# A change to a kernel

A Trainium2 kernel in Tile for eight cores. Each change is traced through the code before it is run; then its result is given, and at the end why.

## The inputs

From the reference program:

~~~python
D_MODEL = 2048
BATCH = 1
SEQ = 1024
DEPTH = 1
N_MIXERS = 2
EPS = 1e-6
CONV_WIDTH = 3
CONV_DIM = D_MODEL
GLA_HEADS = 4
GLA_KEY_DIM = D_MODEL // 2
GLA_VAL_DIM = D_MODEL
GLA_HEAD_K = GLA_KEY_DIM // GLA_HEADS
GLA_HEAD_V = GLA_VAL_DIM // GLA_HEADS
GLA_GATE_RANK = 16
GATE_LOGIT_NORMALIZER = 16.0
GLA_CHUNK = 64
GLA_IN_DIM = 2 * GLA_KEY_DIM + 2 * GLA_VAL_DIM + GLA_GATE_RANK
kernel_name = "hybrid_shortconv_gla_interleaved"
_drawn_inputs = setup_float32
def setup_float32(seed: int = 0) -> dict:
    key = jax.random.key(0)
    ks = jax.random.split(key, 16)
    nrm = lambda k, shape, s: jax.random.normal(k, shape, jnp.float32) * s
    return {
        "x": nrm(ks[0], (BATCH, SEQ, D_MODEL), 1.0),
        "norm0_w": 1.0 + nrm(ks[1], (D_MODEL,), 0.02),
        "conv0_w_in": nrm(ks[2], (D_MODEL, 4 * CONV_DIM), D_MODEL ** -0.5),
        "conv0_w_conv": nrm(ks[3], (CONV_DIM, CONV_WIDTH), CONV_WIDTH ** -0.5),
        "conv0_w_out": nrm(ks[4], (CONV_DIM, D_MODEL), CONV_DIM ** -0.5),
        "norm1_w": 1.0 + nrm(ks[5], (D_MODEL,), 0.02),
        "gla1_w_in": nrm(ks[6], (D_MODEL, GLA_IN_DIM), D_MODEL ** -0.5),
        "gla1_w_gk2": nrm(ks[7], (GLA_GATE_RANK, GLA_KEY_DIM), GLA_GATE_RANK ** -0.5),
        "gla1_b_gk2": nrm(ks[8], (GLA_KEY_DIM,), 0.01),
        "gla1_gn_w": 1.0 + nrm(ks[9], (GLA_HEAD_V,), 0.02),
        "gla1_w_out": nrm(ks[10], (GLA_VAL_DIM, D_MODEL), GLA_VAL_DIM ** -0.5),
        "norm_f_w": 1.0 + nrm(ks[11], (D_MODEL,), 0.02),
    }
def setup_float32(seed=0):
    import zlib
    import numpy as np
    out = dict(_drawn_inputs(seed))
    spreads = {}
    factors = {}
    for name, (base, spread) in spreads.items():
        noise = np.random.default_rng([zlib.crc32(name.encode()), seed]).standard_normal(out[name].shape)
        drawn = base * np.exp(spread * noise) if base else spread * noise
        out[name] = __import__('jax').numpy.asarray(drawn.astype(out[name].dtype))
    for name, factor in factors.items():
        out[name] = (out[name] * factor).astype(out[name].dtype)
    return out
def setup_inputs():
    return {k: jnp.asarray(v).astype(jnp.bfloat16) for k, v in setup_float32(0).items()}
~~~

## The kernel

This version passes the check below.

~~~python
import concourse.bass as bass
from concourse import mybir
from concourse.masks import make_identity
from concourse.libnrt import (
    PhysicalAddress,
    get_dma_mask_from_physical,
    logical_to_physical_core_id,
)
F32 = mybir.dt.float32
BF16 = mybir.dt.bfloat16
ACT = mybir.ActivationFunctionType
ALU = mybir.AluOpType
AX = mybir.AxisListType
ENG = mybir.EngineType
R = 8
T = 1024
D = 2048
P = 128
KT = D // P
HT = 512
QT = 256
CW = D // R
PARTS = (1, 1, 1, 1, 1, 1, 1, 2)
EPS = 1e-6
RG = [list(range(8))]
ORDER = (1, 2, 3, 0)
K_OUTER = 12
def input_shard_spec():
    eight = ("core_a", "core_b", "hbm")
    return {"conv0_w_out": (None, eight), "conv0_w_conv": (eight, None)}
def kernel(tc, ins, outs):
    nc = tc.nc
    with tc.manual_schedule(engines={ENG.PE, ENG.DVE, ENG.Activation, ENG.Pool, ENG.SP}):
        _body(tc, nc, ins, outs)
def _body(tc, nc, ins, outs):
    x = ins["x"][0]
    w_in = ins["conv0_w_in"]
    w_out = ins["conv0_w_out"]
    w_conv = ins["conv0_w_conv"]
    n0 = ins["norm0_w"]
    nf = ins["norm_f_w"]
    out = outs[0][0]
    pid = nc.gpsimd.partition_id()
    with (
        tc.sbuf_pool(name="big", bufs=1) as big,
        tc.sbuf_pool(name="wk", bufs=2) as wk,
        tc.sbuf_pool(name="wo", bufs=3) as wob,
        tc.psum_pool(name="ps", bufs=8) as ps,
    ):
        n0_t = wob.tile([1, D], BF16, name="ob")
        n0_f = big.tile([P, KT], F32, name="n0_f")
        wc_t = big.tile([P, 2, 3], BF16, name="wc_t")
        wc_f = big.tile([P, 2, 3], F32, name="wc_f")
        nf_b = big.tile([P, CW], BF16, name="nf_b")
        xT = [big.tile([P, KT, HT], BF16, name=f"xT{h}") for h in range(2)]
        wt = big.tile([P, KT, 4, CW], BF16, name="wt")
        wo = big.tile([P, KT, CW], BF16, name="wo")
        x_own = big.tile([P, T // P, CW], BF16, name="x_own")
        ones = big.tile([P, P], F32, name="ones")
        ident = big.tile([P, P], BF16, name="ident")
        warm = wk.tile([P, HT], BF16, name="warm")
        diag = big.tile([P, P], F32, name="diag")
        r_own = big.tile([P, P], F32, name="r_own")
        xo = wob.tile([P, D], BF16, name="ob")
        one = big.tile([1, 1], BF16, name="one")
        eps_t = big.tile([P, 1], F32, name="eps_t")
        tiny = big.tile([P, 1], F32, name="tiny")
        mhalf = big.tile([P, 1], F32, name="mhalf")
        PIECES = {"A": (0, HT, (0, 1)), "B1": (HT, QT, (0, 1)), "B2a": (HT + QT, QT, (0,)), "B2b": (HT + QT, P, (1,)), "B2c": (HT + QT + P, P, (1,))}
        y = {n: big.tile([P, len(c), t], BF16, name=f"y{n}") for n, (_, t, c) in PIECES.items()}
        ya = {n: big.tile([P, R, len(c), t], BF16, name=f"ya{n}") for n, (_, t, c) in PIECES.items()}
        NT = T // P
        fin = [big.tile([P, R, n, CW // n + 2], BF16, name=f"fin{t}") for t, n in enumerate(PARTS)]
        cu = [big.tile([P, 2 + T], F32, name=f"cu{c}") for c in range(2)]
        r_b = big.tile([P, R, P], F32, name="r_b")
        r2_b = big.tile([P, T], F32, name="r2_b")
        r_f = r_b[:].rearrange("p r f -> p (r f)")
        def new():
            return ps.tile([P, HT], F32, name="mm")
        nc.vector.memset(warm[:], 0.0)
        nc.vector.memset(one[:], 1.0)
        nc.vector.memset(eps_t[:], EPS)
        nc.vector.memset(mhalf[:], -0.5)
        nc.vector.memset(ones[:], 1.0)
        for c in range(2):
            nc.vector.memset(cu[c][:, 0:2], 0.0)
        w_g = w_in.rearrange("k (g c) -> k g c", g=4)
        def load_w(eng, p, j):
            eng.dma_start(
                out=wt[:, j, :, :], in_=w_g[j * P : (j + 1) * P, :, bass.ds(p * CW, CW)]
            )
        def load_x(h, k, n):
            nc.sync.dma_start_transpose(
                out=xT[h][:, k : k + n, :], in_=x[h * HT : (h + 1) * HT, k * P : (k + n) * P]
            )
        nc.sync.dma_start(out=n0_t[:], in_=n0[:].unsqueeze(0))
        pid_act = nc.scalar.partition_id()
        for gs in (slice(1, 3), slice(0, 4, 3)):
            nc.scalar.dma_start(
                out=wt[:, 0, gs, :], in_=w_g[0:P, gs, bass.ds(pid_act * CW, CW)]
            )
        load_w(nc.scalar, pid_act, 2)
        load_x(0, 0, 1)
        load_x(0, 1, 1)
        for k in range(2, KT, 2):
            load_x(0, k, 2)
        for q in range(0, KT, 4):
            load_x(1, q, 4)
        load_w(nc.gpsimd, pid, 1)
        load_w(nc.gpsimd, pid, 3)
        for j in range(4, KT):
            load_w(nc.gpsimd, pid, j)
            if j == 7:
                nc.gpsimd.dma_start(out=xo[:], in_=x[bass.ds(pid * P, P), :])
        make_identity(nc, ident[:])
        with nc.allow_non_contiguous_dma(reason="small"):
            nc.gpsimd.dma_start(out=wc_t[:], in_=w_conv.rearrange("(c p) w -> p c w", p=P))
        pw = new()
        def warm_up(n):
            for _ in range(n):
                nc.tensor.matmul(pw[:], lhsT=warm[:, 0:P], rhs=warm[:], start=True, stop=True)
        warm_up(6)
        pn = new()
        for k in range(KT):
            nc.tensor.matmul(
                pn[:, k : k + 1], lhsT=n0_t[:, k * P : (k + 1) * P], rhs=one[:], start=True, stop=True
            )
        warm_up(2)
        nc.vector.tensor_copy(n0_f[:], pn[:, 0:KT])
        def scale_w(j):
            nc.vector.tensor_scalar(
                out=wt[:, j, :, :], in0=wt[:, j, :, :], scalar1=n0_f[:, j : j + 1],
                scalar2=None, op0=ALU.mult,
            )
        def own_rstd():
            sq = [wk.tile([P, 1], F32, name=n) for n in ("s1", "s2")]
            s3 = wk.tile([P, 1], F32, name="s3")
            for i in range(2):
                junk = wk.tile([P, HT], F32, name="zr")
                nc.scalar.activation(
                    junk[:].bitcast(BF16), xo[:, i * (D // 2) : (i + 1) * (D // 2)], ACT.Square,
                    accum_out=sq[i][:],
                )
            return sq, s3
        def mm_in(pt, g, c, t0, tn, ks):
            h, o = t0 // HT, t0 % HT
            for k in ks:
                nc.tensor.matmul(
                    pt[:, 0:tn], lhsT=wt[:, k, g, c * P : (c + 1) * P], rhs=xT[h][:, k, o : o + tn],
                    start=(k == 0), stop=(k == KT - 1),
                )
        class Mix:
            def __init__(self, c, t0, tn, dst):
                self.c, self.t0, self.tn, self.dst = c, t0, tn, dst
                self.rs, self.r2s = r_f[:, t0 : t0 + tn], r2_b[:, t0 : t0 + tn]
            def tmp(self, n):
                return wk.tile([P, HT], F32, name=n)[:, 0 : self.tn]
            def cc(self, p):
                self.cr = self.tmp("cr")
                nc.vector.tensor_tensor(self.cr, p[:, 0 : self.tn], self.r2s, op=ALU.mult)
            def u(self, p):
                v0, self.v1 = self.tmp("v0"), self.tmp("v1")
                c, tn, o = self.c, self.tn, 2 + self.t0
                v1 = self.v1
                nc.vector.tensor_tensor(cu[c][:, o : o + tn], p[:, 0:tn], self.cr, op=ALU.mult)
                nc.scalar.activation(v0, cu[c][:, o - 2 : o - 2 + tn], ACT.Copy, scale=wc_f[:, c, 0:1])
                nc.vector.scalar_tensor_tensor(
                    v1, cu[c][:, o - 1 : o - 1 + tn], wc_f[:, c, 1:2], v0, op0=ALU.mult, op1=ALU.add
                )
                nc.vector.scalar_tensor_tensor(
                    v1, cu[c][:, o : o + tn], wc_f[:, c, 2:3], v1, op0=ALU.mult, op1=ALU.add
                )
                nc.vector.tensor_tensor(v1, v1, self.rs, op=ALU.mult)
            def z(self, p):
                zr = self.tmp("zr")
                nc.vector.tensor_tensor(zr, p[:, 0 : self.tn], self.rs, op=ALU.mult)
                nc.scalar.activation(zr, zr, ACT.Silu)
                nc.vector.tensor_tensor(self.v1, zr, self.v1, op=ALU.mult)
            def b(self, p):
                for d, lo, n in self.dst:
                    nc.vector.tensor_tensor(
                        d, p[:, lo : lo + n], self.v1[:, lo : lo + n], op=ALU.mult
                    )
            def step(self, g, p):
                (self.b, self.cc, self.u, self.z)[g](p)
            def gates(self, gs):
                for g in gs:
                    p = new()
                    mm_in(p, g, self.c, self.t0, self.tn, range(KT))
                    self.step(g, p)
        def lhs_y(tt, k):
            r, c = k // 2, k % 2
            if tt < 4:
                return ya["A"][:, r, c, tt * P : (tt + 1) * P]
            if tt < 6:
                return ya["B1"][:, r, c, (tt - 4) * P : (tt - 3) * P]
            if c:
                return ya["B2b" if tt == 6 else "B2c"][:, r, 0, :]
            return ya["B2a"][:, r, 0, (tt - 6) * P : (tt - 5) * P]
        def mm_out(po, tt, ks, first, last, lo=0, n=CW):
            for i, k in enumerate(ks):
                nc.tensor.matmul(
                    po[:, 0:n], lhsT=lhs_y(tt, k), rhs=wo[:, k, lo : lo + n],
                    start=(first and i == 0), stop=(last and i == len(ks) - 1),
                )
        def pre_norm(po, tt, i, added):
            w = CW // PARTS[tt]
            s = fin[tt][:, 0, i, :]
            if added:
                rs = po[:, 0:w]
            else:
                rs = wk.tile([P, CW], F32, name="rs")[:, 0:w]
                nc.vector.tensor_tensor(rs, po[:, 0:w], x_own[:, tt, i * w : (i + 1) * w], op=ALU.add)
            junk = wk.tile([P, CW], BF16, name="junk")
            with nc.allow_low_precision(reason="one rounding of the finished partial sum"):
                nc.scalar.activation(junk[:, 0:w], rs, ACT.Square, accum_out=s[:, w : w + 1])
            nc.vector.tensor_tensor(s[:, 0:w], rs, nf_b[:, i * w : (i + 1) * w], op=ALU.mult)
        def finish(tt):
            f = fin[tt]
            w = CW // PARTS[tt]
            s1, s2, s3 = (wk.tile([P, 1], F32, name=n) for n in ("s1", "s2", "s3"))
            nc.vector.tensor_reduce(
                s1[:], f[:, :, :, w : w + 1].rearrange("p r n o -> p (r n) o"), axis=AX.XY, op=ALU.add
            )
            nc.scalar.activation(s2[:], s1[:], ACT.Sqrt, scale=1.0 / D, bias=eps_t[:])
            nc.vector.reciprocal(s3[:], s2[:])
            ob = wob.tile([P, R, CW], BF16, name="ob")
            o_v = out[tt * P : (tt + 1) * P, :].rearrange("p (r c) -> p r c", r=R)
            n = 4 if tt == 7 else 1
            parts = [slice(i * R // n, (i + 1) * R // n) for i in range(n)]
            for h in parts:
                nc.vector.tensor_scalar(
                    ob[:, h, :].rearrange("p r (n c) -> p (r n) c", n=PARTS[tt]),
                    f[:, h, :, 0:w].rearrange("p r n c -> p (r n) c"),
                    s3[:], None, op0=ALU.mult,
                )
            for arm in tc.SwitchCoreId([ENG.SP], 128):
                if arm.logical % R == 0:
                    for h in parts:
                        nc.sync.dma_start(out=o_v[:, h, :], in_=ob[:, h, :])
        for gs in (slice(1, 3), slice(0, 4, 3)):
            nc.vector.tensor_scalar(
                out=wt[:, 0, gs, :], in0=wt[:, 0, gs, :], scalar1=n0_f[:, 0:1], scalar2=None, op0=ALU.mult
            )
        for k in range(1, 9):
            scale_w(k)
        sq, s3 = own_rstd()
        nc.vector.tensor_scalar(s3[:], sq[0][:], sq[1][:], 1.0 / D, op0=ALU.add, op1=ALU.mult)
        nc.vector.tensor_scalar(s3[:], s3[:], EPS, None, op0=ALU.add)
        nc.gpsimd.tensor_tensor(s3[:], s3[:], mhalf[:], op=ALU.pow)
        nc.vector.tensor_scalar(diag[:], ident[:], s3[:], None, op0=ALU.mult)
        for k in range(9, KT):
            scale_w(k)
        nc.vector.tensor_copy(wc_f[:], wc_t[:])
        pt = {(g, c): new() for g in ORDER for c in range(2) if (g, c) != (0, 1)}
        for k in range(K_OUTER):
            for (g, c), t in pt.items():
                mm_in(t, g, c, 0, HT, [k])
            if k == 9:
                pr = new()
                nc.tensor.matmul(pr[:, 0:P], lhsT=ones[:], rhs=diag[:], start=True, stop=True)
                nc.scalar.activation(r_own[:], pr[:, 0:P], ACT.Copy)
                with tc.collective(replica_groups=RG, shared_outs=[r_b[:]], sems=1) as cc:
                    inc = cc.remote_dma_broadcast_einops(
                        r_b[:], r_own[:], remote_sem=cc.sems[0], repeat="R p f -> S p R f"
                    )
                    cc.wait_inc(cc.sems[0], inc, acquire=[r_b[:]])
                for h in range(2):
                    s = slice(h * HT, (h + 1) * HT)
                    nc.scalar.activation(r2_b[:, s], r_f[:, s], ACT.Square)
        for f in fin:
            nc.gpsimd.memset(f[:].rearrange("p r n c -> p (r n c)").bitcast(F32), 0.0)
        nc.gpsimd.dma_start(out=wo[:], in_=w_out.rearrange("(k p) c -> p k c", p=P))
        nc.gpsimd.dma_start(
            out=x_own[:], in_=x[:, bass.ds(pid * CW, CW)].rearrange("(t p) c -> p t c", p=P)
        )
        nc.gpsimd.dma_start(
            out=nf_b[:], in_=nf[bass.ds(pid * CW, CW)].unsqueeze(0).to_broadcast([P, CW])
        )
        with tc.collective(
            replica_groups=RG,
            shared_outs=[t[:] for t in ya.values()] + [t[:] for t in fin],
            sems=len(PIECES) + NT,
        ) as cc:
            sem_y = dict(zip(PIECES, cc.sems))
            sem_f = cc.sems[len(PIECES) :]
            def gather_y(*names):
                inc = [
                    cc.remote_dma_broadcast_einops(
                        ya[n][:], y[n][:], remote_sem=sem_y[n], repeat="R p c t -> S p R c t"
                    )
                    for n in names
                ]
                for n, i in zip(names, inc):
                    cc.wait_inc(sem_y[n], i, acquire=[ya[n][:]])
            def gather_f(tts):
                for arm in tc.SwitchCoreId([ENG.Pool]):
                    me = arm.logical % R
                    phys = [
                        logical_to_physical_core_id(arm.logical - me + q, arm.node_id_4, trn_type="TRN2")
                        for q in range(R)
                    ]
                    masks = [get_dma_mask_from_physical(q, phys[0]) for q in phys]
                    pa = PhysicalAddress.from_phys(phys[0])
                    for tt in tts:
                        if me == 0:
                            cc.wait_inc(
                                sem_f[tt], PARTS[tt] * sum(m.bit_count() for m in masks[1:]),
                                acquire=[fin[tt][:, 1:R, :, :]],
                            )
                        else:
                            w = CW // PARTS[tt] + 1
                            for i in range(PARTS[tt]):
                                cc.remote_dma(
                                    fin[tt][:, me, i, 0:w], fin[tt][:, 0, i, 0:w],
                                    remote_sem=sem_f[tt], pid=pa.pnc, routing_id=pa.rid,
                                    dma_engine_mask=masks[me],
                                )
            def out_tile(tt):
                po = new()
                mm_out(po, tt, range(KT), True, True)
                pre_norm(po, tt, 0, False)
            for g, c in sorted(pt, key=lambda gc: gc[1]):
                mm_in(pt[g, c], g, c, 0, HT, range(K_OUTER, KT))
            m = Mix(0, 0, HT, [(y["A"][:, 0, :], 0, HT)])
            for g in ORDER:
                m.step(g, pt[g, 0])
            m = Mix(1, 0, HT, [(y["A"][:, 1, :], 0, HT)])
            for g in ORDER[:3]:
                m.step(g, pt[g, 1])
            m.gates([0])
            gather_y("A")
            m = Mix(0, HT, HT, [(y["B1"][:, 0, :], 0, QT), (y["B2a"][:, 0, :], QT, QT)])
            m.gates(ORDER)
            gather_y("B2a")
            m = Mix(1, HT, QT, [(y["B1"][:, 1, :], 0, QT)])
            m.gates(ORDER)
            gather_y("B1")
            for tt in range(5):
                out_tile(tt)
                gather_f([tt])
                if tt >= 2:
                    finish(tt - 2)
            m = Mix(1, HT + QT, QT, [(y["B2b"][:, 0, :], 0, P), (y["B2c"][:, 0, :], P, P)])
            m.gates(ORDER[:2])
            nc.scalar.activation(tiny[:], eps_t[:], ACT.Silu)
            m.gates(ORDER[2:3])
            nc.scalar.activation(tiny[:], eps_t[:], ACT.Sqrt)
            m.gates(ORDER[3:])
            gather_y("B2b", "B2c")
            finish(3)
            out_tile(5)
            gather_f([5])
            finish(4)
            for tt in (6, 7):
                w = CW // PARTS[tt]
                for i in range(PARTS[tt]):
                    po = new()
                    nc.tensor.matmul(
                        po[:, 0:w], lhsT=ident[:], rhs=x_own[:, tt, i * w : (i + 1) * w],
                        start=True, stop=False,
                    )
                    mm_out(po, tt, range(0, KT, 2), False, False, i * w, w)
                    mm_out(po, tt, range(1, KT, 2), False, True, i * w, w)
                    pre_norm(po, tt, i, True)
                if tt == 6:
                    finish(5)
            gather_f([6, 7])
            finish(6)
            finish(7)
~~~

## The check

Each version is built for the chip and then run in the instruction-level simulator with its race detector on. The run must end, and the outputs must be finite and agree with the reference within bounds. A version can fail by a data race, a semaphore race, a deadlock, NaN or inf, wrong values, a read of memory that it has not written, or a refusal by the build. The simulator fills memory that was never written with NaN and refuses most reads of bytes that still belong to an earlier tile. Tile gives a tile its slot at its first write; tiles of one tag take their slots in the order in which the code first writes them, while other ready work may be reordered; a deadlock over slots is found when the kernel is built.

## Change 1, to the kernel above

~~~diff
--- before.py
+++ after.py
@@ -67,9 +67,10 @@
         tiny = big.tile([P, 1], F32, name="tiny")
         mhalf = big.tile([P, 1], F32, name="mhalf")
         PIECES = {"A": (0, HT, (0, 1)), "B1": (HT, QT, (0, 1)), "B2a": (HT + QT, QT, (0,)), "B2b": (HT + QT, P, (1,)), "B2c": (HT + QT + P, P, (1,))}
+        NT = T // P
         y = {n: big.tile([P, len(c), t], BF16, name=f"y{n}") for n, (_, t, c) in PIECES.items()}
         ya = {n: big.tile([P, R, len(c), t], BF16, name=f"ya{n}") for n, (_, t, c) in PIECES.items()}
-        NT = T // P
+        snd = big.tile([P, CW // 2 + 2], BF16, name="snd")
         fin = [big.tile([P, R, n, CW // n + 2], BF16, name=f"fin{t}") for t, n in enumerate(PARTS)]
         cu = [big.tile([P, 2 + T], F32, name=f"cu{c}") for c in range(2)]
         r_b = big.tile([P, R, P], F32, name="r_b")
@@ -99,7 +100,6 @@
             nc.scalar.dma_start(
                 out=wt[:, 0, gs, :], in_=w_g[0:P, gs, bass.ds(pid_act * CW, CW)]
             )
-        load_w(nc.scalar, pid_act, 2)
         load_x(0, 0, 1)
         load_x(0, 1, 1)
         for k in range(2, KT, 2):
@@ -107,25 +107,24 @@
         for q in range(0, KT, 4):
             load_x(1, q, 4)
         load_w(nc.gpsimd, pid, 1)
-        load_w(nc.gpsimd, pid, 3)
-        for j in range(4, KT):
+        make_identity(nc, ident[:])
+        for j in range(2, KT):
             load_w(nc.gpsimd, pid, j)
             if j == 7:
                 nc.gpsimd.dma_start(out=xo[:], in_=x[bass.ds(pid * P, P), :])
-        make_identity(nc, ident[:])
         with nc.allow_non_contiguous_dma(reason="small"):
             nc.gpsimd.dma_start(out=wc_t[:], in_=w_conv.rearrange("(c p) w -> p c w", p=P))
         pw = new()
         def warm_up(n):
             for _ in range(n):
                 nc.tensor.matmul(pw[:], lhsT=warm[:, 0:P], rhs=warm[:], start=True, stop=True)
-        warm_up(6)
+        warm_up(4)
         pn = new()
         for k in range(KT):
             nc.tensor.matmul(
                 pn[:, k : k + 1], lhsT=n0_t[:, k * P : (k + 1) * P], rhs=one[:], start=True, stop=True
             )
-        warm_up(2)
+        warm_up(4)
         nc.vector.tensor_copy(n0_f[:], pn[:, 0:KT])
         def scale_w(j):
             nc.vector.tensor_scalar(
@@ -205,7 +204,7 @@
                 )
         def pre_norm(po, tt, i, added):
             w = CW // PARTS[tt]
-            s = fin[tt][:, 0, i, :]
+            s = snd[:] if i else fin[tt][:, 0, 0, :]
             if added:
                 rs = po[:, 0:w]
             else:
@@ -215,7 +214,7 @@
             with nc.allow_low_precision(reason="one rounding of the finished partial sum"):
                 nc.scalar.activation(junk[:, 0:w], rs, ACT.Square, accum_out=s[:, w : w + 1])
             nc.vector.tensor_tensor(s[:, 0:w], rs, nf_b[:, i * w : (i + 1) * w], op=ALU.mult)
-        def finish(tt):
+        def finish(tt, on_act=False):
             f = fin[tt]
             w = CW // PARTS[tt]
             s1, s2, s3 = (wk.tile([P, 1], F32, name=n) for n in ("s1", "s2", "s3"))
@@ -229,11 +228,12 @@
             n = 4 if tt == 7 else 1
             parts = [slice(i * R // n, (i + 1) * R // n) for i in range(n)]
             for h in parts:
-                nc.vector.tensor_scalar(
-                    ob[:, h, :].rearrange("p r (n c) -> p (r n) c", n=PARTS[tt]),
-                    f[:, h, :, 0:w].rearrange("p r n c -> p (r n) c"),
-                    s3[:], None, op0=ALU.mult,
-                )
+                dst = ob[:, h, :].rearrange("p r (n c) -> p (r n) c", n=PARTS[tt])
+                src = f[:, h, :, 0:w].rearrange("p r n c -> p (r n) c")
+                if on_act:
+                    nc.scalar.activation(dst, src, ACT.Copy, scale=s3[:])
+                else:
+                    nc.vector.tensor_scalar(dst, src, s3[:], None, op0=ALU.mult)
             for arm in tc.SwitchCoreId([ENG.SP], 128):
                 if arm.logical % R == 0:
                     for h in parts:
@@ -280,10 +280,11 @@
         with tc.collective(
             replica_groups=RG,
             shared_outs=[t[:] for t in ya.values()] + [t[:] for t in fin],
-            sems=len(PIECES) + NT,
+            sems=len(PIECES) + NT + 1,
         ) as cc:
             sem_y = dict(zip(PIECES, cc.sems))
-            sem_f = cc.sems[len(PIECES) :]
+            sem_f = cc.sems[len(PIECES) : -1]
+            sem_l = cc.sems[-1]
             def gather_y(*names):
                 inc = [
                     cc.remote_dma_broadcast_einops(
@@ -293,7 +294,7 @@
                 ]
                 for n, i in zip(names, inc):
                     cc.wait_inc(sem_y[n], i, acquire=[ya[n][:]])
-            def gather_f(tts):
+            def arms():
                 for arm in tc.SwitchCoreId([ENG.Pool]):
                     me = arm.logical % R
                     phys = [
@@ -301,21 +302,24 @@
                         for q in range(R)
                     ]
                     masks = [get_dma_mask_from_physical(q, phys[0]) for q in phys]
-                    pa = PhysicalAddress.from_phys(phys[0])
-                    for tt in tts:
-                        if me == 0:
-                            cc.wait_inc(
-                                sem_f[tt], PARTS[tt] * sum(m.bit_count() for m in masks[1:]),
-                                acquire=[fin[tt][:, 1:R, :, :]],
-                            )
-                        else:
-                            w = CW // PARTS[tt] + 1
-                            for i in range(PARTS[tt]):
-                                cc.remote_dma(
-                                    fin[tt][:, me, i, 0:w], fin[tt][:, 0, i, 0:w],
-                                    remote_sem=sem_f[tt], pid=pa.pnc, routing_id=pa.rid,
-                                    dma_engine_mask=masks[me],
-                                )
+                    yield me, PhysicalAddress.from_phys(phys[0]), masks
+            def send(tt, me, pa, masks):
+                if me:
+                    w = CW // PARTS[tt] + 1
+                    cc.remote_dma(
+                        fin[tt][:, me, 0, 0:w], fin[tt][:, 0, 0, 0:w], remote_sem=sem_f[tt],
+                        pid=pa.pnc, routing_id=pa.rid, dma_engine_mask=masks[me],
+                    )
+            def receive(tt, me, pa, masks):
+                if me == 0:
+                    cc.wait_inc(
+                        sem_f[tt], sum(m.bit_count() for m in masks[1:]),
+                        acquire=[fin[tt][:, 1:R, 0, :]],
+                    )
+            def gather_f(tt):
+                for where in arms():
+                    send(tt, *where)
+                    receive(tt, *where)
             def out_tile(tt):
                 po = new()
                 mm_out(po, tt, range(KT), True, True)
@@ -336,35 +340,46 @@
             m = Mix(1, HT, QT, [(y["B1"][:, 1, :], 0, QT)])
             m.gates(ORDER)
             gather_y("B1")
-            for tt in range(5):
+            for tt in range(6):
                 out_tile(tt)
-                gather_f([tt])
+                gather_f(tt)
                 if tt >= 2:
-                    finish(tt - 2)
+                    finish(tt - 2, tt % 2 == 1)
             m = Mix(1, HT + QT, QT, [(y["B2b"][:, 0, :], 0, P), (y["B2c"][:, 0, :], P, P)])
-            m.gates(ORDER[:2])
+            m.gates(ORDER[:1])
+            finish(4)
+            m.gates(ORDER[1:2])
             nc.scalar.activation(tiny[:], eps_t[:], ACT.Silu)
             m.gates(ORDER[2:3])
             nc.scalar.activation(tiny[:], eps_t[:], ACT.Sqrt)
             m.gates(ORDER[3:])
             gather_y("B2b", "B2c")
-            finish(3)
-            out_tile(5)
-            gather_f([5])
-            finish(4)
-            for tt in (6, 7):
-                w = CW // PARTS[tt]
-                for i in range(PARTS[tt]):
-                    po = new()
-                    nc.tensor.matmul(
-                        po[:, 0:w], lhsT=ident[:], rhs=x_own[:, tt, i * w : (i + 1) * w],
-                        start=True, stop=False,
-                    )
-                    mm_out(po, tt, range(0, KT, 2), False, False, i * w, w)
-                    mm_out(po, tt, range(1, KT, 2), False, True, i * w, w)
-                    pre_norm(po, tt, i, True)
-                if tt == 6:
-                    finish(5)
-            gather_f([6, 7])
+            finish(5)
+            H = CW // 2
+            def last_even(tt, lo, n):
+                po = new()
+                nc.tensor.matmul(
+                    po[:, 0:n], lhsT=ident[:], rhs=x_own[:, tt, lo : lo + n], start=True, stop=False
+                )
+                mm_out(po, tt, range(0, KT, 2), False, False, lo, n)
+                return po
+            def last_odd(po, tt, i, lo, n):
+                mm_out(po, tt, range(1, KT, 2), False, True, lo, n)
+                pre_norm(po, tt, i, True)
+            p6 = last_even(6, 0, CW)
+            p7 = last_even(7, 0, H)
+            last_odd(p6, 6, 0, 0, CW)
+            last_odd(p7, 7, 0, 0, H)
+            for where in arms():
+                send(6, *where)
+                send(7, *where)
+            last_odd(last_even(7, H, H), 7, 1, H, H)
+            inc = cc.remote_dma_broadcast_einops(
+                fin[7][:, :, 1, :], snd[:], remote_sem=sem_l, repeat="R p f -> S p R f"
+            )
+            for where in arms():
+                receive(6, *where)
+                receive(7, *where)
+            cc.wait_inc(sem_l, inc, acquire=[fin[7][:, :, 1, :]])
             finish(6)
             finish(7)
~~~

### Trace

1. Hunks in the diff's order.
 - `NT` moves up. New tile `snd`, [128, 130] BF16, in `big`.
 - `load_w(nc.scalar, pid_act, 2)` goes; the Pool loop now covers j = 2..15. `make_identity` moves ahead of it.
 - Warm-up counts change from 6/2 to 4/4, on `pw`.
 - `pre_norm` targets `snd[:]` when i is 1.
 - `finish` gains `on_act`, a ScalarE copy with scale `s3`.
 - The collective gets one more semaphore, `sem_l`.
 - `gather_f` is split into `arms`, `send` and `receive`; only part 0 is sent.
 - The tail is reordered: tile 5 joins the loop, `last_even`/`last_odd` interleave tiles 6 and 7, and the second half of tile 7 is broadcast from `snd` into `fin[7][:, :, 1, :]`.

2. Loads. Does every j of `wt` still get loaded? j=0 comes from ScalarE's two DMAs, j=1 from Pool, j=2..15 from `for j in range(2, KT)`. `xo` is still loaded at j == 7. `ident` is written by `make_identity`, and its first reader is the `diag` multiply, a tracked dependency. All 16 slices have one writer each.

3. Warm-up. `pw` is written by matmuls with `start=True, stop=True` and is never read. `pn` is a different tile of tag `mm`, so a different bank. The counts change time only.

4. `finish` with `on_act`. The loop runs tt = 0..5, so `finish(tt - 2, tt % 2 == 1)` gives finish(0, False), finish(1, True), finish(2, False), finish(3, True). Then come finish(4), finish(5), finish(6) and finish(7), each tile once. Is the new operand legal? `nc.scalar.activation(dst, src, ACT.Copy, scale=s3[:])` reads BF16 SBUF with a [128,1] F32 pointer scale, as the ScalarE page allows, and writes BF16 SBUF. With PARTS 1, `dst` is [128, 8, 256] and `src` is `f[:, :, :, 0:256]` rearranged to the same shape. `s3` comes from VectorE's reciprocal, and Tile orders that edge.

5. Slots. Tag `ob` has 3 slots: `n0_t`, `xo`, then one `ob` per finish. The order of first writes is unchanged: finish(0) takes the third slot, and finish(1) takes that of `n0_t`, whose readers ended long before. `s1`, `s2`, `s3` have 2 slots each, all freed by forward work. No finish waits on anything later in its own queues.

6. PSUM in the tail. `p6` and `p7` are open together. `p6` starts with the identity matmul, then even k; `p7` does the same before `last_odd(p6, ...)`. Can `p7`'s `start=True` wipe bits of `p6`? Each is a [128, 512] F32 tile, 2 KiB, one bank. The PSUM page limits the clear to the bank of the output, so the groups stay apart. The third group calls `new()` again; eight slots suffice.

7. Operands of the tail. Tile 6, even k gives c = 0, so `ya["B2a"][:, r, 0, 0:128]`; tile 7 reads 128:256. Odd k reads B2b and B2c. Tile 5 uses `tt < 6`, hence B1, columns 128:256, gathered before the loop. For the last half, lo = 128 and n = 128: `x_own[:, 7, 128:256]`, `wo[:, k, 128:256]`, `nf_b[:, 128:256]`. The columns agree.

8. Semaphores. `sems=5 + 8 + 1` = 14; `cc.sems[5:-1]` gives eight for `sem_f`, and the last is `sem_l`. For tile 7 each of cores 1..7 now sends once, and the wait drops the factor `PARTS[tt]`, so the counts match. `sem_l` has one broadcast and one `wait_inc` of its returned count. No semaphore serves two transfers.

9. Hang over the Pool queue. Per core: sends 6 and 7, the broadcast, receives 6 and 7, then the wait on `sem_l`. Core 0's receive comes after its own broadcast, and other cores' sends need their own earlier compute and the gathers issued before it. No cycle appears.

10. Races on `fin[7]`. Sends land in `fin[7][:, me, 0, 0:129]` on core 0; broadcasts land in `fin[7][:, rank, 1, :]` on all cores. Local writes go to `fin[7][:, 0, 0, :]`. These are disjoint in the third index. The memset of `fin` precedes the collective that lists it in `shared_outs`. `finish(7)` follows both acquires.

11. Who writes `snd`? The tile is 130 columns wide: CW // 2 + 2 = 130. Its only writers are in `pre_norm(po, 7, 1, True)` with w = 128: `accum_out=s[:, w : w + 1]` writes column 128, and `nc.vector.tensor_tensor(s[:, 0:w], ...)` writes columns 0..127. Column 129 has no writer. Does the memset loop cover it? It reads `for f in fin:`, and `fin` does not contain `snd`. Before the change this half lived in `fin[7][:, 0, 1, :]`, whose pad column was zeroed by that loop.

12. Who reads column 129? `cc.remote_dma_broadcast_einops(fin[7][:, :, 1, :], snd[:], ...)` takes all 130 columns as source. The sends, by contrast, stop at `0:w` with w = CW // PARTS + 1, excluding the pad. So the broadcast reads two bytes in each of 128 partitions that were never written, on every core.

13. Does the pad reach an output? It lands in `fin[7][:, rank, 1, 129]`. `finish(7)` reads column 128 for the sum and 0:128 for the scaling, so column 129 is not consumed. Values would be right; the fault is the read itself, which the check lists as a failure. Whether the simulator inspects a DMA's source for the NaN fill is not printed in the code; that is the remaining doubt.

14. Weighing. The other places close: banks at `ps.tile([P, HT], F32, ...)`, counts at the `receive` wait, tile coverage at the loop bounds. The unwritten pad column of `snd` is read on every schedule by the broadcast, before any output of tile 7. The forecast is a refusal over a read of never-written memory, with a pass possible only if the copy of an unused NaN pad goes unchecked.

Verdict before the run: it reads memory that it has not written, or goes out of bounds (chance of passing: 27 in 100).

### Result

The version read memory that it had not written, or went out of bounds.

~~~text
concourse.bass_interp.WorkerFailure: Worker process crashed during simulation: 1 (exit code 1), 2 (exit code 1), 3 (exit code 1), 4 (exit code 1), 5 (exit code 1), 6 (exit code 1), 7 (exit code 1), 8 (exit code 1)
Worker 1 raised RuntimeError: Attempt to read data for sbuf tensor snd_140 (id: 36) accessed memory that's partially uninitialized
(The other workers' errors are in this exception's `raised`, and on stderr.)
~~~

## Trying a fix

Steps 11 and 12 found it: `snd_140`, called "partially uninitialized" on workers 1 to 8, is the 130-column `snd`, whose column 129 nobody writes before the broadcast reads it. A zero beside the `fin` memsets supplies the pad and keeps the transfer's shape.

~~~diff
--- before.py
+++ after.py
@@ -271,4 +271,5 @@
         for f in fin:
             nc.gpsimd.memset(f[:].rearrange("p r n c -> p (r n c)").bitcast(F32), 0.0)
+        nc.gpsimd.memset(snd[:].bitcast(F32), 0.0)
         nc.gpsimd.dma_start(out=wo[:], in_=w_out.rearrange("(k p) c -> p k c", p=P))
         nc.gpsimd.dma_start(
~~~

The memset writes all 130 BF16 columns as 65 F32 words, before both writers in `pre_norm` and the broadcast, and Tile orders these local accesses. No tile or semaphore is added. The remaining risk is a fault behind the first one, in the broadcast into `fin[7][:, :, 1, :]` or its wait on `sem_l`, since the run stopped at that read. The disjoint destinations and separate semaphores make a pass likely. Chance of passing: 85 in 100.

The patched version passed the check.

The pass confirms that the unwritten column was the only fault the check finds; the patched version was not run on a chip. The patch removes the read of unwritten bytes with one more Pool memset, and the unused pad still travels. Since no output depends on that pad, by the code the patch changes no result and only quiets the check. Bounding both sides of the broadcast to `H + 1` columns is another place. "on workers 1 to 8": all eight crashed, but the printed text "partially uninitialized" is Worker 1's.

## Why change 1 failed

The rule that a read of bytes never written is refused comes from the check's text. In the passing kernel this half lay in `fin[7][:, 0, 1, :]`: the loop `for f in fin:` zeroed its pad, and `remote_dma` sent only `0:w` with w = 129. The change lost both guards. Only the checker objects, by the code: `finish` reads just `w : w + 1` and `0:w`. Chip: not run.

The trace in hindsight. The forecast was right, by the right cause; steps 11 and 12 decided it.

Step 2 is false in "All 16 slices have one writer each": slice 0 of `wt` is loaded by two DMAs, and VectorE's multiply by `n0_f` later rewrites every slice in place.

Step 8 is false in "No semaphore serves two transfers": `sem_f[tt]` on core 0 counts the sends of seven cores, and `sem_l` counts eight pushes, 16 in all.

Step 10 is false in "disjoint in the third index": sends to `fin[7][:, me, 0, 0:w]` and core 0's own `fin[7][:, 0, 0, :]` share third index 0 and differ in the second, me being 1 to 7.

Step 9 lists "receives 6 and 7, then the wait on `sem_l`" as Pool work: all of these are `cc.wait_inc`, which executes nothing by default; later reads and writes of the acquired buffers wait.

The result settles step 13's doubt: the source of the broadcast is inspected. The pass of the patched version, which only adds the zero, bears this out.

To carry over. When a change moves a send source from a zeroed buffer to a new padded tile, compare the columns its writers fill with the columns the transfer reads, pad included.
